# A change to a kernel

A Trainium2 kernel in raw Bass. Each change is traced through the code before it is run; then its result is given, and at the end why.

## The inputs

From the reference program:

~~~python
D_MODEL = 1024
BATCH = 1
SEQ = 1024
DEPTH = 2
POOL_WINDOWS = (2, 4, 8, 16)
N_POOL_GROUPS = 4
POOL_GROUP = D_MODEL // N_POOL_GROUPS
HEAD_DIM = 64
N_HEADS = D_MODEL // HEAD_DIM
N_KV_HEADS = 4
GROUP_SIZE = N_HEADS // N_KV_HEADS
N_BRANCH = 3
CMP_LEN = 32
CMP_STRIDE = 16
CMP_HIDDEN = 4 * HEAD_DIM
SLC_LEN = 64
N_SEL = 4
WINDOW = 256
Q_BLOCK = 128
FORCED_SCORE = 1.0e4
N_BUCKETS = 32
MAX_DISTANCE = 128
D_FF = (7 * D_MODEL) // 2
N_EXPERTS = 8
TOP_K = 2
EPS = 1e-6
NEG = -1e30
TINY = 1e-30
kernel_name = "yoco_pool_nsa_moe_hybrid"
_drawn_inputs = setup_inputs
def setup_inputs(seed: int = 0) -> dict:
    key = jax.random.key(seed)
    ks = iter(jax.random.split(key, 32))
    f32 = jnp.float32
    def nrm(shape, fan_in):
        return jax.random.normal(next(ks), shape, f32) * (fan_in ** -0.5)
    def gain(shape):
        return 1.0 + 0.05 * jax.random.normal(next(ks), shape, f32)
    n_a = DEPTH // 2
    n_b = DEPTH - n_a
    n_dense = (DEPTH + 1) // 2
    n_moe = DEPTH // 2
    HD = N_HEADS * HEAD_DIM
    return {
        "x": jax.random.normal(next(ks), (BATCH, SEQ, D_MODEL), f32),
        "rel_bias": 0.5 * jax.random.normal(next(ks), (N_BUCKETS, N_HEADS), f32),
        "norm_mix": gain((DEPTH, D_MODEL)),
        "norm_ffn": gain((DEPTH, D_MODEL)),
        "pool_w": nrm((n_a, N_POOL_GROUPS, POOL_GROUP, POOL_GROUP), POOL_GROUP),
        "pool_scale": gain((n_a, D_MODEL)),
        "norm_kv": gain((D_MODEL,)),
        "w_kv": nrm((D_MODEL, 2 * N_BRANCH * N_KV_HEADS * HEAD_DIM), D_MODEL),
        "g_k": gain((N_BRANCH, HEAD_DIM)),
        "cmp_pos": 0.1 * jax.random.normal(next(ks), (2, CMP_LEN, HEAD_DIM), f32),
        "cmp_w1": nrm((2, CMP_LEN * HEAD_DIM, CMP_HIDDEN), CMP_LEN * HEAD_DIM),
        "cmp_w2": nrm((2, CMP_HIDDEN, HEAD_DIM), CMP_HIDDEN),
        "w_qg": nrm((n_b, D_MODEL, HD + N_BRANCH * N_HEADS), D_MODEL),
        "g_q": gain((n_b, HEAD_DIM)),
        "w_o": nrm((n_b, HD, D_MODEL), HD),
        "ffn_wg": nrm((n_dense, D_MODEL, D_FF), D_MODEL),
        "ffn_wu": nrm((n_dense, D_MODEL, D_FF), D_MODEL),
        "ffn_wd": nrm((n_dense, D_FF, D_MODEL), D_FF),
        "router": nrm((n_moe, D_MODEL, N_EXPERTS), D_MODEL),
        "moe_wg": nrm((n_moe, N_EXPERTS, D_MODEL, D_FF), D_MODEL),
        "moe_wu": nrm((n_moe, N_EXPERTS, D_MODEL, D_FF), D_MODEL),
        "moe_wd": nrm((n_moe, N_EXPERTS, D_FF, D_MODEL), D_FF),
    }
def setup_inputs(seed=0):
    import zlib
    import numpy as np
    out = dict(_drawn_inputs(seed))
    spreads = {}
    factors = {'norm_kv': 2.702, 'g_k': 4.384, 'g_q': 4.023}
    for name, (base, spread) in spreads.items():
        noise = np.random.default_rng([zlib.crc32(name.encode()), seed]).standard_normal(out[name].shape)
        drawn = base * np.exp(spread * noise) if base else spread * noise
        out[name] = __import__('jax').numpy.asarray(drawn.astype(out[name].dtype))
    for name, factor in factors.items():
        out[name] = (out[name] * factor).astype(out[name].dtype)
    return out
~~~

## The kernel

This version passes the check below. Parts that the changes do not touch are left out, as marked.

~~~python
import concourse.bass as bass
from concourse import mybir
from contextlib import ExitStack, contextmanager
F32, F32R, I32, U32 = mybir.dt.float32, mybir.dt.float32r, mybir.dt.int32, mybir.dt.uint32
ALU, ACT, AX = mybir.AluOpType, mybir.ActivationFunctionType, mybir.AxisListType
SEQ, TILES, EPS = 1024, 8, 1e-6
N_GRP, GRP = 4, 256
N_EXP = 8
N_HEADS, N_KV, DH = 16, 4, 64
N_BUCKETS = 32
NEG, LOWEST = -1e30, -3.0e38
NEAR, CB = 384, 120
# ... lines 13 to 1187 left out
def attend(nc, qkv, kt_dram, qt, load_q, s_q, ot, s_ot_out, kt, kct, vc, gates, win, cmpb, sel_const, row_valid, ident, ot_dram, first_sum, shared,
           first_out_weights):
    with ExitStack() as ctx:
# ... lines 1191 to 1216 left out
        s_kt, s_values = [sem(f"kt{s}") for s in range(2)], sem("values")
# ... lines 1218 to 1235 left out
        def key_tiles(u):
            i = u // 4
            w0 = max(0, i - 2)
            return ([("cmp", 0, 0)] + [("win", (t - i + 2) * P, t) for t in range(w0, i + 1)]
                    + [("slc", t * P, t) for t in range(i + 1)])
        first_pt = [0]
        for u in range(4 * TILES):
            first_pt.append(first_pt[-1] + len(key_tiles(u)))
        def part(u, b0):
            n, b = len(key_tiles(u)), max(b0, 2)
            return range(first_pt[u] + n * (b - 2) // 6, first_pt[u] + n * (b - 1) // 6) if b0 >= 2 else range(0)
        @block.sync
        def _(sp):
            def load_keys(i):
                sp.dma_start(kt[:, :, :, i * P:(i + 1) * P].bitcast(F32), kt_dram[i * P:(i + 1) * P, :]
                             .rearrange("p (h l t) -> p h l t", l=2, t=P)).then_inc(s_kt[i % 2], 16)
            load_keys(0)
            sp.dma_start(consts[:, :, :], sel_const).then_inc(s_const, 16)
            sp.dma_start(valid[:, :], row_valid).then_inc(s_const, 16)
            sp.dma_start(vs[:, :, :], qkv[:, 768:1024].rearrange("(i p) n -> p i n", p=P)).then_inc(s_values, 16)
            sp.dma_start(vw[:, :, :], qkv[:, 1280:1536].rearrange("(i p) n -> p i n", p=P)).then_inc(s_values, 16)
            load_keys(1)
            for u in range(4 * TILES):
                i, g = divmod(u, 4)
                if g == 0 and i + 2 < TILES:
                    sp.wait_ge(s_kt[i % 2], 16 * (i // 2 + 1))
                    load_keys(i + 2)
                if g == 2 and i + 2 < TILES:
                    sp.wait_ge(s_scores, unit_step(4 * i + 3, 7) + 1)
                    load_q(sp, i + 2)
                sp.wait_ge(s_oevac, u + 1)
                sp.dma_start(ot_dram[:, 2 * g:2 * g + 2, i * P:(i + 1) * P], ot[u % 2][:, :, :]).then_inc(s_ot_out[u % 2], 16)
                if u == 4 * (TILES - 1):
                    sp.wait_ge(s_tr, first_pt[u])
                    sp.wait_ge(s_sel, TILES - 2)
                    first_out_weights(sp)
        @block.gpsimd
        def _(pool):
            def scale_cmp(i):
                pool.wait_ge(s_cscale, i + 1)
                pool.tensor_tensor(p_cmp[i % 2][:, :, :], p_cmp[i % 2][:, :, :],
                                   c_scale[i % 2][:, :].rearrange("p (h a) -> p h a", a=1).to_broadcast([P, N_HEADS, NBL]),
                                   ALU.mult).then_inc(s_cscaled, 1)
            def near_bias(u, r):
                i, g = divmod(u, 4)
                n = (u - 8) * R + r
                pool.wait_ge(s_sel, i - 1)
                if n >= 2:
                    v, q = divmod(n - 2, R)
                    pool.wait_ge(s_sread, unit_step(v + 8, 2 * q) + 1)
                pool.tensor_tensor(near[n % 2][:, :].rearrange("p (b c) -> p b c", c=DH),
                                   win[:, 4 * g + r, P:3 * P].rearrange("p (b c) -> p b c", c=DH),
                                   sel[i % 2][:, g, 2 * i - 2:2 * i + 2].rearrange("p (b a) -> p b a", a=1).to_broadcast([P, 4, DH]),
                                   ALU.add).then_inc(s_near, 1)
            def scale_odd(u, r):
                k = 8 * u + 2 * r
                p = p_slc[u % 2][:, r, 0:(u // 4 + 1) * P]
                pool.wait_ge(s_scale, k // 2 + 1)
                pool.tensor_scalar(p, p, scale[:, k % 8:k % 8 + 1], None, ALU.mult).then_inc(s_odd_scaled, 1)
            scale_cmp(0)
            for u in range(4 * TILES):
                i, g = divmod(u, 4)
                if u == 8:
                    near_bias(u, 0)
                    near_bias(u, 1)
                if u:
                    scale_odd(u - 1, 3)
                if g == 2 and i + 1 < TILES:
                    scale_cmp(i + 1)
                if u >= 8:
                    near_bias(u, 2)
                    near_bias(u, 3)
                scale_odd(u, 1)
                if u >= 8 and u + 1 < 4 * TILES:
                    near_bias(u + 1, 0)
                    near_bias(u + 1, 1)
            scale_odd(4 * TILES - 1, 3)
        @block.scalar
        def _(act):
            def copy_pt(m):
                act.wait_ge(s_tr, m + 1)
                if m >= 4:
                    act.wait_ge(s_pv, m - 3)
                rows = NBL if m in first_pt else P
                act.copy(pt[m % 4][0:rows, :, :], t_ps[m % 2][0:rows, :, :]).then_inc(s_pt, 1)
            def scale_even(k):
                u, b = divmod(k, 8)
                p = p_slc[u % 2][:, b // 2, 0:(u // 4 + 1) * P]
                act.wait_ge(s_scale, k // 2 + 1)
                act.mul(p, p, scale[:, k % 8:k % 8 + 1]).then_inc(s_even_scaled, 1)
            def copy_out(u):
                act.wait_ge(s_pv, first_pt[u + 1])
                if u >= 2:
                    act.wait_ge(s_ot_out[u % 2], 16 * (u // 2))
# ... lines 1330 to 1336 stand in the diff
                act.wait_ge(s_cready, i + 1)
                act.activation(p_cmp[i % 2][:, :, :], p_cmp[i % 2][:, :, :], ACT.Exp, scale=-1.0).then_inc(s_cexp, 1)
            exp_cmp(0)
            for i in range(TILES):
                for g in range(N_KV):
                    u = 4 * i + g
                    if g == 2 and i + 1 < TILES:
                        exp_cmp(i + 1)
                    for b in range(8):
                        k = 8 * u + b
                        if b % 2 == 0:
                            p = p_slc[u % 2][:, b // 2, 0:(i + 1) * P]
                        else:
                            p = p_win[u % 2][:, b // 2, max(0, 2 - i) * P:3 * P]
                        act.wait_ge(s_sread, unit_step(u, b) + 1)
                        if k >= 8:
                            act.wait_ge(s_scale, k // 2 - 3)
                        act.activation(p, p, ACT.Exp, scale=-1.0, bias=neg_max[:, k % 8:k % 8 + 1],
                                       accum_out=sums[:, k % 8:k % 8 + 1]).then_inc(s_exp, 1)
                        if b % 4 == 3:
                            scale_even(k - 3)
                        if u:
                            values_part(u - 1, b)
            for b in range(8):
                values_part(4 * TILES - 1, b)
            copy_out(4 * TILES - 1)
        @block.vector
        def _(dve):
            dve.wait_ge(s_const, 32)
            chain = Chain(dve, s_chain, 0)
            def bc(ap, n):
                return ap.rearrange("p (h a) -> p h a", a=1).to_broadcast([P, ap.shape[1], n])
            def scale_of(k):
                u, b = divmod(k, 8)
                i, g = divmod(u, 4)
                dve.wait_ge(s_exp, k + 2)
                if k >= 8:
                    dve.wait_ge(s_odd_scaled if b // 2 % 2 else s_even_scaled, (k - 8) // 4 + 1)
                at, c = (4 * g + b // 2) * 3 + 1, slice(k % 8, k % 8 + 2)
                chain.step(dve.reciprocal(sums[:, c], sums[:, c]))
                dve.tensor_tensor(scale[:, c], gates[:, i, at:at + 2], sums[:, c], ALU.mult).then_inc(s_scale, 1)
            def scale_win(k):
                u, b = divmod(k, 8)
                p = p_win[u % 2][:, b // 2, max(0, 2 - u // 4) * P:3 * P]
                dve.wait_ge(s_scale, k // 2 + 1)
                dve.tensor_scalar(p, p, scale[:, k % 8:k % 8 + 1], None, ALU.mult).then_inc(s_win_scaled, 1)
            def cmp_bias(i, g):
                n = cmp_step(i, g)
                dve.wait_ge(s_scores, n + 1)
                if i >= 2 and g == 0:
                    dve.wait_ge(s_tr, first_pt[4 * (i - 1)])
                hs = slice(4 * g, 4 * g + 4)
                dve.tensor_tensor(p_cmp[i % 2][:, hs, :], s_ps[n % 2][:, 0:4 * P].rearrange("p (r c) -> p r c", c=P)[:, :, 0:NBL],
                                  cmpb[:, hs, 56 - 8 * i:56 - 8 * i + NBL], ALU.add).then_inc(s_sread, 1)
            def cmp_max(i):
                pc = p_cmp[i % 2]
                dve.wait_ge(s_sread, cmp_step(i, 3) + 1)
                chain.step(dve.tensor_reduce(c_min[:, :], pc[:, :, :], AX.X, ALU.min))
                dve.tensor_tensor(pc[:, :, :], pc[:, :, :], bc(c_min[:, :], NBL), ALU.subtract).then_inc(s_cready, 1)
            def cmp_scale(i):
                pc = p_cmp[i % 2]
                dve.wait_ge(s_cexp, i + 1)
                chain.step(dve.tensor_reduce(c_rs[:, :], pc[:, :, :], AX.X, ALU.add))
                chain.step(dve.reciprocal(c_rs[:, :], c_rs[:, :]))
                if i == 0:
                    chain.step(dve.tensor_scalar(c_rs[:, :], c_rs[:, :], valid[:, 0:1], None, ALU.mult))
                if i >= 2:
                    chain.step(dve.tensor_tensor(shares[:, :, :], pc[:, :, :], bc(c_rs[:, :], NBL), ALU.mult))
                    dve.wait_ge(s_cscaled, i - 1)
                dve.tensor_tensor(c_scale[i % 2][:, :], c_rs[:, :],
                                  gates[:, i, :].rearrange("p (h b) -> p h b", b=3)[:, :, 0], ALU.mult).then_inc(s_cscale, 1)
            def block_scores(i):
                chain.step(dve.tensor_reduce(group_p[:, :, :], shares[:, :, :].rearrange("p (g r) c -> p g c r", r=R), AX.X, ALU.add))
                fours = group_p[:, :, :].rearrange("p g (j c) -> p g j c", c=4)
                chain.step(dve.tensor_reduce(imp[:, :, :], fours[:, :, :, 0:3], AX.X, ALU.add))
                chain.step(dve.scalar_tensor_tensor(out=imp[:, :, :], in0=fours[:, :, :, 3], scalar=0.5, in1=imp[:, :, :],
                                                    op0=ALU.mult, op1=ALU.add))
                chain.step(dve.scalar_tensor_tensor(out=imp[:, :, 1:NSB], in0=fours[:, :, 0:NSB - 1, 3], scalar=0.5,
                                                    in1=imp[:, :, 1:NSB], op0=ALU.mult, op1=ALU.add))
            def select_blocks(i):
# ... lines 1417 to 1427 left out
            def add_bias(u, b):
# ... lines 1429 to 1433 left out
                if u >= 2 and b == 0:
                    dve.wait_ge(s_tr, first_pt[u - 1])
# ... lines 1436 to 1465 left out
                        add_bias(u, b)
                        if b % 2 and 8 * u + b >= 3:
                            scale_of(8 * u + b - 3)
                            scale_win(8 * u + b - 2)
                        if i + 1 < TILES:
                            if g == 1 and b % 2:
                                cmp_bias(i + 1, b // 2)
                            if g == 1 and b == 7:
                                cmp_max(i + 1)
                            if g == 2 and b == 1:
                                cmp_scale(i + 1)
                            if g == 2 and b == 4 and i + 1 >= 2:
                                block_scores(i + 1)
                            if g == 2 and b == 6 and i + 1 >= 2:
                                select_blocks(i + 1)
            scale_of(8 * 4 * TILES - 2)
            scale_win(8 * 4 * TILES - 1)
        @block.tensor
        def _(pe):
            def free_scores(n):
                if n >= 2:
                    pe.wait_ge(s_sread, n - 1)
            def cmp_scores(i, g):
                n = cmp_step(i, g)
                free_scores(n)
                for r in range(R):
                    last = pe.matmul(s_ps[n % 2][:, r * P:(r + 1) * P], qt[i % 2][:, 4 * g + r, :].bitcast(F32), kct[:, g, :],
                                     start=True, stop=True)
                last.then_inc(s_scores, 1)
            def scores(u, b):
                i, g = divmod(u, 4)
                n = unit_step(u, b)
                free_scores(n)
                if g == 0 and b == 0:
                    pe.wait_ge(s_kt[i % 2], 16 * (i // 2 + 1))
                q = qt[i % 2][:, 4 * g + b // 2, :]
                t0 = max(0, i - 2) * P if b % 2 else 0
                for c0 in range(t0, (i + 1) * P, 512):
                    c1 = min(c0 + 512, (i + 1) * P)
                    for hl in range(2):
                        last = pe.matmul(s_ps[n % 2][:, c0 - t0:c1 - t0], q, kt[:, 4 * (b % 2) + g, hl, c0:c1],
                                         start=(hl == 0), stop=(hl == 1))
                last.then_inc(s_scores, 1)
            def of(m):
                u = max(x for x in range(4 * TILES) if first_pt[x] <= m)
                return u, key_tiles(u)[m - first_pt[u]]
            def transpose_p(m):
                u, (branch, col, t) = of(m)
                i, g = divmod(u, 4)
                if branch == "cmp":
                    pe.wait_ge(s_cscaled, i + 1)
                elif branch == "win" and t == max(0, i - 2):
                    pe.wait_ge(s_win_scaled, 4 * u + 4)
                elif branch == "slc" and t == 0:
                    pe.wait_ge(s_even_scaled, 2 * u + 2)
                    pe.wait_ge(s_odd_scaled, 2 * u + 2)
                if m >= 2:
                    pe.wait_ge(s_pt, m - 1)
                for r in range(R):
                    if branch == "cmp":
                        last = pe.transpose(t_ps[m % 2][0:NBL, r, :], p_cmp[i % 2][:, 4 * g + r, :], ident)
                    else:
                        p = (p_win if branch == "win" else p_slc)[u % 2]
                        last = pe.transpose(t_ps[m % 2][:, r, :], p[:, r, col:col + P], ident)
                last.then_inc(s_tr, 1)
            def values(m):
                u, (branch, col, t) = of(m)
                g = u % 4
                pe.wait_ge(s_pt, m + 1)
                start, stop = m == first_pt[u], m + 1 == first_pt[u + 1]
                if m == 0:
                    pe.wait_ge(s_values, 32)
                if start and u >= 2:
                    pe.wait_ge(s_oevac, u - 1)
                rows = NBL if branch == "cmp" else P
                v = vc[:, g, :] if branch == "cmp" else (vw if branch == "win" else vs)[:, t, g * DH:(g + 1) * DH]
                for parity in range(2):
                    last = pe.matmul(o_ps[u % 2][parity * DH:(parity + 1) * DH, 0:2 * P].rearrange("p (a q) -> p a q", a=2), v,
                                     pt[m % 4][0:rows, parity:R:2, :], start=start, stop=stop)
                last.then_inc(s_pv, 1)
# ... lines 1546 to 1552 stand in the diff
                if kind == "cmp":
                    if y == 0:
                        pe.wait_ge(s_q[x % 2], 16 * (x // 2 + 1))
                    cmp_scores(x, y)
                else:
                    scores(x, y)
                if waiting:
                    values_part(*waiting)
                waiting = (x - 1, y) if kind == "unit" and x else None
# ... lines 1562 to 1569 stand in the diff
        new_semaphore = ctx.enter_context(phase_semaphores(nc))
        def sb(n, shape, dt=F32):
            return ctx.enter_context(nc.sbuf_tensor(f"out_{n}", shape, dt))
        def sem(n):
            return new_semaphore(f"out_{n}")
        w_raw = [shared[:, :].rearrange("p (k n) -> p k n", k=HK)] + [sb(f"w_raw{n}", [P, HK, C]) for n in range(1, 4)]
        w_hi, w_lo = sb("w_hi", [P, 2, KT, C], F32R), sb("w_lo", [P, 2, KT, C], F32R)
        ot = [sb(f"ot{s}", [P, KT, P]) for s in range(2)]
        ot_hi = [sb(f"ot_hi{s}", [P, KT, P], F32R) for s in range(2)]
        ot_lo = [sb(f"ot_lo{s}", [P, KT, P], F32R) for s in range(2)]
        xt = [sb(f"x{s}", [P, D]) for s in range(2)]
        x2 = [sb(f"x2{s}", [P, D]) for s in range(3)]
        ht = [sb(f"h{s}", [P, D]) for s in range(2)]
        hT = [sb(f"hT{s}", [P, KT, P]) for s in range(2)]
        squares, g = sb("squares", [P, D]), sb("g", [P, D])
        r = sb("r", [P, KT, N_EXP])
        ss, rs, minus_half = sb("ss", [P, TILES]), sb("rs", [P, TILES]), sb("minus_half", [P, 1])
        acc = [ctx.enter_context(nc.psum_tensor(f"out_acc{s}", [P, D], F32)) for s in range(2)]
        t_ps = ctx.enter_context(nc.psum_tensor("out_t", [P, KT, P], F32))
        l_ps = [ctx.enter_context(nc.psum_tensor(f"out_l{s}", [P, N_EXP], F32)) for s in range(2)]
        s_w = [s_wo_first] + [sem(f"w{n}") for n in range(1, 4)]
        s_ot, s_x = [sem(f"ot{s}") for s in range(2)], [sem(f"x{s}") for s in range(2)]
        s_g, s_r, s_half, s_seen, s_chain = (sem(n) for n in ("g", "r", "half", "seen", "chain"))
        s_whi, s_wlo, s_othi, s_otlo, s_mm, s_x2, s_sq, s_rs, s_h, s_t, s_hT, s_l, s_logits = (
            sem(n) for n in ("whi", "wlo", "othi", "otlo", "mm", "x2", "sq", "rs", "h", "t", "hT", "l", "logits"))
        s_x2_out, s_h_out = [sem(f"x2_out{s}") for s in range(3)], [sem(f"h_out{s}") for s in range(2)]
        block = ctx.enter_context(nc.Block())
        def rows(dram, i):
            return dram[i * P:(i + 1) * P, :]
        @block.sync
        def _(sp):
            def load_rows(i):
                if i >= 2:
                    sp.wait_ge(s_otlo, i - 1)
                if i == TILES - 1:
                    for s in range(2):
                        sp.wait_ge(s_ot_out[s], 16 * 2 * TILES)
                sp.dma_start(ot[i % 2][:, :, :], ot_rows[:, :, i * P:(i + 1) * P]).then_inc(s_ot[i % 2], 16)
            def load_x(i):
                if i >= 2:
                    sp.wait_ge(s_x2, i - 1)
                sp.dma_start(xt[i % 2][:, :], rows(x1, i)).then_inc(s_x[i % 2], 16)
            def load_weights(n):
                c, half = divmod(n, 2)
                sp.dma_start(w_raw[n][:, :, :], w_o[c * P:(c + 1) * P, half * HK * C:(half + 1) * HK * C]
                             .rearrange("p (k n) -> p k n", k=HK)).then_inc(s_w[n], 16)
            load_rows(0)
            for n in range(1, 4):
                load_weights(n)
            load_rows(1)
            load_x(0)
            load_x(1)
            sp.dma_start(g[:, :], broadcast_rows(gain, D)).then_inc(s_g, 16)
            sp.dma_start(r[:, :, :], router.rearrange("(k p) e -> p k e", p=P)).then_inc(s_r, 16)
            for i in range(TILES):
                sp.wait_ge(s_x2, i + 1)
                sp.dma_start(rows(x2_rows, i), x2[i % 3][:, :]).then_inc(s_x2_out[i % 3], 16)
                if i + 2 < TILES:
                    load_rows(i + 2)
                    load_x(i + 2)
                sp.wait_ge(s_h, i + 1)
                sp.dma_start(rows(h_rows, i), ht[i % 2][:, :]).then_inc(s_h_out[i % 2], 16)
            for s in range(3):
                sp.wait_ge(s_x2_out[s], 16 * len(range(s, TILES, 3)))
            for s in range(2):
                sp.wait_ge(s_h_out[s], 16 * TILES // 2)
        @block.gpsimd
        def _(pool):
            pool.memset(minus_half[:, :], -0.5).then_inc(s_half, 1)
            pool.wait_ge(s_half, 1)
            for i in range(TILES):
                pool.wait_ge(s_sq, i + 1)
                pool.sem_inc(s_seen, 1)
                row_rstd(pool, Chain(pool, s_chain, i), rs[:, i:i + 1], ss[:, i:i + 1], D, minus_half[:, :]).then_inc(s_rs, 1)
        @block.scalar
        def _(act):
            def weights_hi(n):
                c, half = divmod(n, 2)
                act.wait_ge(s_w[n], 16)
                act.copy(w_hi[:, c, half * HK:(half + 1) * HK, :], w_raw[n][:, :, :]).then_inc(s_whi, 1)
# ... lines 1650 to 1752 left out
def route(nc, logits, consts, before, token_ids, slots, weights, jobs, slot_ids, slot_to, slot_weights):
    E3 = LONGEST * N_EXP
    NR = MAX_JOBS + 1
    with ExitStack() as ctx:
# ... lines 1757 to 1824 left out
        def _(dve):
# ... lines 1826 to 1834 left out
            def best(out, values, top):
                reduce(top, values, ALU.max)
                do(hit[:, :, :], values, last(top, N_EXP), ALU.is_equal)
# ... lines 1838 to 2135 left out
~~~

## The check

Each version is built for the chip and then run in the instruction-level simulator with its race detector on. The run must end, and the outputs must be finite and agree with the reference within bounds. A version can fail by a data race, a semaphore race, a deadlock, NaN or inf, wrong values, a read of memory that it has not written, or a refusal by the build. The simulator fills memory that was never written with NaN and refuses most reads of bytes that still belong to an earlier tile.

## Change 1, to the kernel above

~~~diff
--- before.py
+++ after.py
@@ -1330,7 +1330,7 @@
                 act.copy(ot[u % 2][:, :, :], o_ps[u % 2][:, 0:2 * P].rearrange("p (a q) -> p a q", a=2)).then_inc(s_oevac, 1)
             def values_part(u, b):
                 for m in part(u, b):
-                    if m == first_pt[u] + 1 and u >= 1:
+                    if m == first_pt[u] + 3 and u >= 1:
                         copy_out(u - 1)
                     copy_pt(m)
             def exp_cmp(i):
@@ -1546,7 +1546,8 @@
             def values_part(u, b):
                 for m in part(u, b):
                     transpose_p(m)
-                    if m >= 2:
+                    if m >= 3 and m % 2:
+                        values(m - 3)
                         values(m - 2)
             waiting = None
             for kind, x, y in order:
@@ -1562,8 +1563,8 @@
             values_part(*waiting)
             for b in range(8):
                 values_part(4 * TILES - 1, b)
-            values(first_pt[-1] - 2)
-            values(first_pt[-1] - 1)
+            for m in range((first_pt[-1] - 2) // 2 * 2, first_pt[-1]):
+                values(m)
 def project_out(nc, ot_rows, w_o, x1, gain, router, ident, x2_rows, h_rows, logits, shared, s_wo_first, s_ot_out):
     C, HK = 512, KT // 2
     with ExitStack() as ctx:
~~~

### Trace

1. Hunk one, ScalarE `values_part`: `copy_out(u - 1)` moves from before `copy_pt(first_pt[u] + 1)` to before `copy_pt(first_pt[u] + 3)`; it touches `o_ps`, `ot`, `s_pv`, `s_oevac`. Hunk two, TensorE `values_part`: after `transpose_p(m)`, odd m >= 3 now issues `values(m - 3)` and `values(m - 2)`; even m issues none. It touches `pt`, `o_ps`, `s_pt`, `s_pv`. Hunk three, the TensorE tail: `values(m)` from `(first_pt[-1] - 2) // 2 * 2` to the end.

2. Is every m covered once, in order? m=3 gives values 0,1; m=5 gives 2,3; m=7 gives 4,5. An odd m issues the even m-3 and odd m-2. For the end, the unit lengths are 1+(i+1-max(0,i-2))+(i+1): i=0: 3, i=1: 5, i=2: 7, i=3: 8, 9, 10, 11, 12. Sum 65, times 4 is 260 = first_pt[-1]. The last m is 259, odd, giving 256 and 257. The tail is range(258, 260). Each value is issued once, in order.

3. Does the part split cover all m? For b 2..7 the ranges run from n*0//6 to n*6//6, so all n. With n=3: b=2: 0..0 empty; b=3: 0..1; b=4: 1..1 empty; b=5: 1..2; b=6 empty; b=7: 2..3.

4. Is `m == first_pt[u] + 3` reached? For i=0, n=3, a unit's m values are first_pt[u]+0, +1, +2. Index +3 belongs to the next unit, so within `part(u, b)` the condition is never true for u=1,2,3. Units 1..3 have u >= 1 and i=0: `copy_out(0)`, `copy_out(1)` and `copy_out(2)` are never called. For u=4 (n=5), m=first_pt[4]+3=15 calls `copy_out(3)`.

5. What follows for `s_oevac`? `copy_out(u)` is the increment printed, `act.copy(ot[u % 2]...).then_inc(s_oevac, 1)`. Three of 32 calls vanish, so s_oevac ends at 29: u=3..30 from the loop are 28, plus the final `copy_out(31)`. The sync queue waits `sp.wait_ge(s_oevac, u + 1)`, needing 32 by u=31.

6. Trip by hand on TensorE: `values(first_pt[u])` with u >= 2 waits `s_oevac >= u - 1`. For u=2, first_pt=6: `values(6)` waits s_oevac >= 1. It is issued at m=9, the first tile of unit 3. On ScalarE, m=6,7,8,9,... continue without `copy_out`; `copy_pt(m)` waits `s_pv >= m - 3`.

7. With s_oevac at 0, TensorE stops at `values(6)`; s_pv then is 6 (values 0..5). ScalarE: `copy_pt(9)` needs s_tr >= 10, met by transpose 9 before values(6), and s_pv >= 6, met. `copy_pt(10)` needs s_tr >= 11, but transpose_p(10) follows values(6) on the tensor queue. So ScalarE stops at `copy_pt(10)`, or earlier at an `s_sread` wait whose scores TensorE has not issued. The first `copy_out` that survives sits before `copy_pt(15)`, later in ScalarE's program order. TensorE waits on s_oevac, ScalarE waits on TensorE: a cycle.

8. Is there another increment of `s_oevac` that could free it? The printed waits on it are in sync and `values`; the only printed increment is in `copy_out`, called from `values_part` and once after the loop. The omitted lines of `attend` are the declarations, `order`, `number`, `cmp_step` and `unit_step`, part of the vector block and of its helpers; the ScalarE block is complete in the listing, with a few lines at 1330-1336 also shown by the diff. Nothing in them evacuates `o_ps`.

9. Would pairing by itself stall? `copy_pt(m)` waits `s_pv >= m - 3`, i.e. values(m-4) done. For even m=6: values(2) was issued at trip 5, fine. For odd m=7: s_pv >= 4, values(3) was issued at trip 5 too. Transpose_p(m) waits s_pt >= m-1, copy of m-2: for m=7, copy_pt(5) needs s_pv >= 2, issued at trip 3. No cycle there. `pt` has four slots and each overwrite keeps its wait.

10. Could a race be met before the stall? `o_ps[0]` reuse by unit 2 is the guarded access, and the guard blocks. Sync waits at s_oevac >= 1 and stores nothing of `ot`. Up to values(5) all guards are unchanged.

11. The finding: units 1 to 3 have only three key tiles, so their evacuations are skipped and the queues lock at `values(6)` on every schedule. Forecast: a hang.

Verdict before the run: it deadlocks (chance of passing: 3 in 100).

### Result

The version deadlocked.

~~~text
DeadlockException: Deadlock detected!
simulate(): machine quiescent with 40 timeline(s) still parked — deadlock:
  core 0 I-10894: parked on SemWait { wait: SyncWait { sync_type: semaphore, id: 129, ant_name: Some("att_oevac"), wait_mode: sem_ge_imm, wait_value: Some(1), wait_reg: None }, receive_overhead_ns: 29 }
  core 0 I-6081: parked on SemWait { wait: SyncWait { sync_type: semaphore, id: 129, ant_name: Some("att_oevac"), wait_mode: sem_ge_imm, wait_value: Some(1), wait_reg: None }, receive_overhead_ns: 0 }
  core 0 I-6192: parked on SemWait { wait: SyncWait { sync_type: semaphore, id: 116, ant_name: Some("att_scale"), wait_mode: sem_ge_imm, wait_value: Some(18), wait_reg: None }, receive_overhead_ns: 35 }
[cut]
~~~

## Trying a fix

Steps 4 and 6 found this: the two `att_oevac` waits for 1 fit the sync queue at u = 0 and `values(6)`, and `att_scale` at 18 fits Pool's `scale_odd(4, 1)`, downstream. The message is cut. Three-tile units reach index 2, so `copy_out` belongs there.

~~~diff
--- before.py
+++ after.py
@@ -1331,5 +1331,5 @@
             def values_part(u, b):
                 for m in part(u, b):
-                    if m == first_pt[u] + 3 and u >= 1:
+                    if m == first_pt[u] + 2 and u >= 1:
                         copy_out(u - 1)
                     copy_pt(m)
~~~

Every unit has a tile at index 2, so all 32 evacuations run. `copy_out(u - 1)` needs `values(first_pt[u] - 1)`, issued by trip first_pt[u] + 2 at the latest; that transpose needs only `copy_pt(first_pt[u])`, already done. The new risk is the three-tile unit with odd first_pt: that trip follows the next scores in the left-out `order`. Those scores seem to need no exponential ScalarE still owes, so a second deadlock looks unlikely. Chance of passing: 92 in 100.

The patched version passed the check.

The run confirms that the evacuations at index 2 close the hang; the patched version was not run on a chip. It cures the fault and gives up one tile of the intended delay in the units that have a tile at index 3. The forecast's "needs only `copy_pt(first_pt[u])`" is false: in a three-tile unit index 2 is the first "slc" tile, which also waits on `s_even_scaled` and `s_odd_scaled`. Its reading of `order` guessed at left-out lines.

## Why change 1 failed

The rule comes from the code: a call keyed to an offset from `first_pt[u]` inside `for m in part(u, b)` runs only in units with more key tiles than that offset. Before the change the offset was `+ 1`, which exists in every unit. A chip would hang too (not run): the Trainium skill's page on debugging hangs names an unsatisfiable set of semaphore waits as a cause.

The trace in hindsight. Step 4 decided it, with steps 6 and 7 closing the cycle.

Step 8's "Nothing in them evacuates `o_ps`" holds of the omitted lines; read of the lines at 1330-1336 it would be false, since these include `act.copy(ot[u % 2]...)` from `o_ps` with `then_inc(s_oevac, 1)`, the body of `copy_out` itself. The conclusion stands, since that body is the increment step 8 had already counted, and no call of `copy_out` is reached before the queues lock. Step 8 also rested in part on left-out vector lines; the parked `att_oevac` waits show that no increment arrived.

Step 7 left two stopping places for ScalarE. TensorE holds `values_part(3, 3)` in `waiting` until the scores of unit 4, b = 4 are out, if the left-out `order` runs the units in sequence; ScalarE then likely stops at the `s_sread` wait of unit 4, b = 5, ahead of `copy_pt(10)`. The pairing cleared in step 9 remains in the patched version. Step 11 names the wrong units: the calls dropped while handling units 1 to 3 are the evacuations of units 0 to 2, as step 4 has it.

To carry over. When a call is moved to a fixed offset inside a loop of varying length, evaluate that offset for the shortest trip and count how many increments of its semaphore remain.
